# A change to a kernel

A Trainium2 kernel in raw Bass. Each change is traced through the code before it is run; then its result is given, and at the end why.

## The inputs

From the reference program:

~~~python
D_MODEL = 1024
BATCH = 1
SEQ = 256
DEPTH = 2
GRID_W = 64
CTX_LEN = 256
N_MIXERS = 3
D_FF = 4 * D_MODEL
DEEPNORM_ALPHA = (2 * DEPTH) ** 0.25
DEEPNORM_BETA = (8 * DEPTH) ** -0.25
LN_EPS = 1e-5
RMS_EPS = 1e-6
GLA_HEADS = 4
GLA_DK = D_MODEL // 2
GLA_DV = D_MODEL
GLA_HK = GLA_DK // GLA_HEADS
GLA_HV = GLA_DV // GLA_HEADS
GLA_RANK = 16
GLA_GATE_NORM = 16.0
GLA_CHUNK = 64
GLA_IN = 2 * GLA_DK + 2 * GLA_DV + 2 * GLA_RANK
SSD_DI = 2 * D_MODEL
SSD_HEADDIM = 64
SSD_HEADS = SSD_DI // SSD_HEADDIM
SSD_GROUPS = 8
SSD_REP = SSD_HEADS // SSD_GROUPS
SSD_STATE = 128
SSD_CONV = 5
SSD_CHUNK = 64
SSD_GN = SSD_GROUPS * SSD_STATE
SSD_CONV_DIM = SSD_DI + 2 * SSD_GN
SSD_IN = SSD_DI + SSD_CONV_DIM + 2 * SSD_HEADS
HY_ORDER = 2
HY_SHORT = 3
HY_EMB = 33
HY_FW = 64
HY_DECAY_TARGET = 1e-2
HY_FAST_DECAY = 0.3
HY_SLOW_DECAY = 1.5
HY_FILTER_GAIN = 0.05
HEAD_DIM = 64
ROPE_BASE = 10000.0
EPS = 1e-6
NEG_INF = -1e30
Q_BLOCK = 128
NA_HEADS = 8
NA_WIN_R = 8
NA_WIN_C = 16
def setup_inputs(seed=0):
    out = dict(first_inputs(seed))
    for name, value in second_inputs(seed + 1).items():
        if name != "x":
            out[name + "_2"] = value
    return out
def setup_inputs(seed=0):
    import zlib
    import numpy as np
    out = dict(_drawn_inputs(seed))
    spreads = {}
    factors = {'gla_b_a2': 5.122,
     'gla_norm': 8.0,
     'ssd_conv_b': 8.0,
     'ssd_d': 8.0,
     'ssd_norm': 8.0,
     'na_rpb_2': 8.0,
     'na_q_g_2': 8.0,
     'na_k_g_2': 8.0,
     'mla_cq_g_2': 8.0,
     'mla_ckv_g_2': 6.794,
     'mla_q_g_2': 8.0,
     'mla_k_g_2': 8.0,
     'diff_q_g_2': 8.0,
     'diff_k_g_2': 8.0,
     'diff_lk1_2': 5.045,
     'diff_lq2_2': 8.0,
     'diff_lk2_2': 3.063,
     'diff_subln_g_2': 3.768}
    for name, (base, spread) in spreads.items():
        noise = np.random.default_rng([zlib.crc32(name.encode()), seed]).standard_normal(out[name].shape)
        drawn = base * np.exp(spread * noise) if base else spread * noise
        out[name] = __import__('jax').numpy.asarray(drawn.astype(out[name].dtype))
    for name, factor in factors.items():
        out[name] = (out[name] * factor).astype(out[name].dtype)
    return out
~~~

## The kernel

This version passes the check below. Parts that the changes do not touch are left out, as marked.

~~~python
import math
from contextlib import ExitStack
import concourse.bass as bass
from concourse import mybir
from concourse.alu_op_type import AluOpType as ALU
F32 = mybir.dt.float32
F32R = mybir.dt.float32r
U8 = mybir.dt.uint8
ACT = mybir.ActivationFunctionType
AX_X = mybir.AxisListType.X
P = 128
D = 1024
KD = D // P
NCTX = 256
NLAT = 256
T = NCTX + NLAT
TT = T // P
CTX, LAT, ALL = (0, NCTX), (NCTX, T), (0, T)
# ... lines 19 to 25 left out
GH, GDK, GDV = 4, 128, 256
GRANK = 16
GATE_NORM = 16.0
SG, SREP, SHD, SN = 8, 4, 64, 128
SH = SG * SREP
SDI = SH * SHD
# ... lines 32 to 35 left out
NAH, MLH, DFH = 8, 8, 4
MQK, MNOPE, MROPE = 96, 64, 32
# ... lines 38 to 43 left out
VS = KD // VK
FIRST = 3
AHEAD = 2
MIX_BANKS = (1, 2, 3)
LATENT_BANKS = (1, 2)
AM = 2 * SLOT // P
# ... lines 50 to 70 left out
        self.phases = {}
# ... lines 72 to 75 left out
    def sem(self, name):
        if name not in self.sems:
            self.sems[name] = self.ctx.enter_context(self.nc.semaphore(name))
            self.total[name] = self.base[name] = 0
        return self.sems[name]
    def tick(self, name, by=1):
        sem = self.sem(name)
        self.total[name] += by * self.times
        return sem
    def nth(self, name, n):
        self.sem(name)
        return self.base[name] + n
    def all(self, name):
        self.sem(name)
        return self.total[name]
    def stage(self):
        self.base = dict(self.total)
        return self.nc.Block(no_gpsimd_drain=True)
    def plan(self, phase, sources, ends, engine, low=None, banks=BANKS):
        first, t0 = len(self.slots), len(self.tiles)
        for n, (src, kt, w) in enumerate(sources):
# ... lines 97 to 111 left out
                self.release.append(("product_done", len(self.tiles)))
# ... lines 113 to 117 left out
        self.phases[phase] = (first, len(sources), t0, len(self.tiles) - t0)
    def slot(self, n):
        _, kt, w, _ = self.slots[n]
        return self.wslots[:, n % RAW, 0:kt * w].rearrange("p (k w) -> p k w", k=kt)
    def part(self, buffer, n):
        _, kt, w, _ = self.slots[n]
        return buffer[:, (self.round_nth[n] - 1) % RING, 0:kt * w].rearrange("p (k w) -> p k w", k=kt)
    def stream(self, sp, phase, ahead=False):
        first, count, _, _ = self.phases[phase]
        self.load(sp, first + (0 if ahead else count) + RAW - 1)
# ... lines 128 to 141 left out
    def weights_split(self, n):
        return self.sem(f"weights_split_{self.slots[n][3]}"), self.split_nth[n]
# ... lines 144 to 154 left out
    def split_weights(self, engine, name, upto):
        upto = min(upto, len(self.slots) - 1)
        for n in range(self.next_split[name], upto + 1):
            if self.slots[n][3] == name:
                engine.wait_ge(self.sem("weights_rounded"), self.round_nth[n])
                engine.tensor_tensor(self.part(self.wlo_r, n), self.slot(n), self.part(self.whi, n), ALU.subtract)\
                    .then_inc(self.tick(f"weights_split_{name}"), 1)
        self.next_split[name] = max(self.next_split[name], upto + 1)
    def last_slot(self, g):
        return self.tiles[g][0]
    def passes(self, n, cols, parts):
        hi, lo = self.part(self.whi_r, n), self.part(self.wlo_r, n)
        out = []
        for k in range(self.slots[n][1]):
            xh, xl = parts(k)
            out += [(hi[:, k, cols], xh), (hi[:, k, cols], xl), (lo[:, k, cols], xh)]
        return out
# ... lines 172 to 180 left out
    def evacuated(self, g):
        _, engine, nth = self.tiles[g]
        return self.sem(f"evacuated_{engine}"), nth + 1
    def reads_out(self, g):
        return self.tick(f"evacuated_{self.tiles[g][1]}")
    def bank(self, g):
        return self.psum[:, self.banks[g][0], :]
# ... lines 188 to 190 left out
    def product(self, pe, g, out_of, pairs, first=True, last=True, frees=True):
# ... lines 192 to 215 left out
        s0, _, t0, _ = self.phases[phase]
# ... lines 217 to 219 left out
        s0, _, t0, _ = self.phases[phase]
        n, g0 = s0 + s, t0 + s // VS * TT
# ... lines 222 to 228 left out
    def sb(self, stack, name, shape, dt=F32):
        self.names[name] = self.names.get(name, -1) + 1
        if self.names[name]:
            name += f"_{self.names[name]}"
        return stack.enter_context(self.nc.sbuf_tensor(name, shape, dt))
# ... lines 234 to 239 left out
        b.psum = ctx.enter_context(nc.psum_tensor("psum", [P, 8, 512], F32))
# ... lines 241 to 244 left out
        b.H1 = b.sb(ctx, "h1", [P, KD, T])
        b.H2 = b.sb(ctx, "h2", [P, KD, T])
        b.ident = b.sb(ctx, "ident", [P, P])
        b.snake = b.sb(ctx, "snake", [P, P])
        b.ones = b.sb(ctx, "ones", [P, P])
        b.half_ones = b.sb(ctx, "half_ones", [P, P])
        b.cols = b.sb(ctx, "cols", [P, 5, P])
        b.eps = b.sb(ctx, "eps", [P, 2])
        b.mod1 = b.sb(ctx, "mod1", [P, DEPTH, 48, 2])
# ... lines 254 to 273 left out
C_SILU, C_LNG, C_LNB, C_CONVB = (0, 0), (0, 32), (0, 64), (0, 96)
C_NORMG, C_SSDN, C_BADA2, C_GLAN, C_GLAB, C_CQG, C_CKVG, C_SUBLN = \
    (1, 0), (1, 16), (1, 32), (1, 80), (1, 82), (1, 90), (1, 96), (1, 100)
C_NAQ, C_NAK, C_DFQ, C_DFK, C_MLQ, C_MLK, C_LAM = (1, 102), (1, 104), (1, 106), (1, 108), (1, 110), (1, 112), (1, 114)
C_ADAB, C_DTB, C_ALOG = (2, 0), (2, 96), (2, 97)
C_CONVW = (3, 0)
def column(b, where, n, rows=P):
    t = where[0] + (where[1] + n) // P
    j = (where[1] + n) % P
    return b.cols[0:rows, t, j:j + 1]
# ... lines 284 to 326 left out
    z0, g0 = 3744, 5280
    def mix(l, r):
        a, u = g0 + r * D, d["w_br_2"][l, r]
        gate = tiles(d["w_in_2"][l][:, a:a + D], KD)
# ... lines 331 to 352 left out
def ada_step(b, pe, phase, i, bank, own=False):
    s0, _, t0, _ = b.phases[phase]
# ... lines 355 to 362 left out
        ins = pe.matmul(b.psum[32 * q:32 * q + 32, bank, :], b.ada_c[:, blk, k, :],
                        b.slot(n)[:, 0, q % 2 * 512:(q % 2 + 1) * 512], start=k == 0, stop=k == KD - 1,
                        skip_group_check=True)
# ... lines 366 to 371 left out
    before = ADA_ROUND[phase] + r
    act.wait_ge(b.sem("product_done"), g + 1)
# ... lines 374 to 379 left out
        ins = pe.transpose(b.psum[:, bank, t * P:(t + 1) * P], b.ada_flat[:, t * P:(t + 1) * P], b.ident[:])
# ... lines 381 to 388 left out
    bias = b.cols[:, where[0], where[1] + m0:where[1] + m0 + AM].rearrange("p (q t) -> p q t", q=4)
# ... lines 390 to 402 left out
        elif not blk and vec in (2, 5):
# ... lines 404 to 406 left out
    st = ExitStack()
# ... lines 408 to 429 left out
            def _(pool):
                pool.memset(b.ada_c[:], 0.0).then_inc(b.tick("stationary_cleared"), 1)
                pool.memset(rows[:], 0.0).then_inc(b.tick("rows_cleared"), 1)
                pool.memset(b.eps[:, 0:1], LN_EPS / ALPHA ** 2)
                pool.memset(b.eps[:, 1:2], RMS_EPS)
                b.split_weights(pool, "pool", b.phases["gla_a"][0] + RING - 1)
# ... lines 436 to 519 left out
def input_parts(b, st, raw=None):
# ... lines 521 to 528 left out
def modulate_tile(b, dve, l, part, seg, k):
    sh, sc = (0, KD) if part == 0 else (3 * KD, 4 * KD)
    raw_free(b, dve, k)
    for v, (a, e) in enumerate((LAT, CTX)):
        if seg == LAT and v == 1:
            continue
        ins = dve.tensor_scalar(b.raw[:, k % 2, a:e], b.H1[:, k, a:e], b.mod1[:, l, sc + k, v:v + 1],
                                b.mod1[:, l, sh + k, v:v + 1], ALU.mult, ALU.add)
    ins.then_inc(b.tick("modulated"), 1)
def round_input(b, act, k, seg):
    act.wait_ge(b.sem("modulated"), b.nth("modulated", k + 1))
    act.activation(b.UH_r[:, k, seg[0]:seg[1]], b.raw[:, k % 2, seg[0]:seg[1]], ACT.Copy)\
        .then_inc(b.tick("input_rounded"), 1)
def split_input(b, dve, k, seg):
# ... lines 543 to 566 stand in the diff
        b = self.b
        if m < self.late:
            engine.wait_ge(b.sem("centred"), b.nth("centred", m + 1))
        else:
            engine.wait_ge(*b.evacuated(self.g0 + m))
    def tensor_shift(self, pe):
        b = self.b
        pe.wait_ge(*b.evacuated(self.g0))
        pe.matmul(b.psum[:, self.SHIFT, 0:self.n], b.ones[:], self.tile(0), start=True, stop=True)\
            .then_inc(b.tick("mean_spread"), 1)
    def tensor_last(self, pe):
        b = self.b
        def add(bank, src, first):
# ... lines 580 to 590 left out
    def scalar(self, act, m):
# ... lines 592 to 599 left out
        act.activation(self.sq[:, m % self.RING, :], self.tile(m), ACT.Square).then_inc(b.tick("tile_squared"), 1)
    def vector(self, dve):
        b = self.b
        def centre(m):
            dve.tensor_tensor(self.tile(m), self.tile(m), self.shift[:], ALU.subtract).then_inc(b.tick("centred"), 1)
# ... lines 605 to 610 left out
        def add_square(m):
            if m >= 2:
                dve.wait_ge(b.sem("squares_summed"), b.nth("squares_summed", m - 1))
            dve.wait_ge(b.sem("tile_squared"), b.nth("tile_squared", m + 1))
            dve.tensor_tensor(self.acc[:, 1, :], self.sq[:, 0, :] if m == 1 else self.acc[:, 1, :], self.sq[:, m % self.RING, :],
                              ALU.add).then_inc(b.tick("squares_summed"), 1)
        for m in range(KD):
            if m >= self.late:
                centre(m)
# ... lines 620 to 626 stand in the diff
                for j in range(self.late):
                    centre(j)
                for j in range(1, self.late):
                    add_tile(j)
            elif self.late <= m < KD - 1:
                add_tile(m)
def layer_affine(b, act, l, i, seg, k):
    w = (2 * l + i) * KD + k
    x = b.H1[:, k, seg[0]:seg[1]]
    act.activation(x, x, ACT.Identity, bias=column(b, C_LNB, w), scale=column(b, C_LNG, w)).then_inc(b.tick("layer_normed"), 1)
def layer_norm_stage(b, l, i, seg, dst, follow=None):
# ... lines 638 to 640 left out
    MEAN, SUM, SQUARES, RATE = 4, 5, 6, 7
    parts = [(v, x) for v, x in enumerate((LAT, CTX)) if seg == ALL or v == 0]
    w0 = (2 * l + i) * KD
    st = ExitStack()
    with st:
        stat = b.sb(st, "ln_stat", [P, 3, TT])
# ... lines 647 to 651 left out
        with b.stage() as block:
            @block.sync
            def _(sp):
                if follow:
                    b.load(sp, follow[2] + RING + RAW - 1)
            @block.tensor
            def _(pe):
# ... lines 659 to 665 left out
                pe.wait_ge(b.sem("rates_ready"), b.nth("rates_ready", 1))
                spread(RATE, 2).then_inc(b.tick("rate_spread"), 1)
# ... lines 668 to 670 left out
            def _(act):
# ... lines 672 to 679 left out
                for k in range(KD):
                    act.wait_ge(b.sem("scaled"), b.nth("scaled", k + 1))
                    if follow:
                        raw_free(b, act, k)
                        for v, (c, d) in parts:
                            ins = act.activation(b.raw[:, k % 2, c:d], b.H1[:, k, c:d], ACT.Identity,
                                                 bias=gains[:, 1, k, v:v + 1], scale=gains[:, 0, k, v:v + 1])
                        ins.then_inc(b.tick("modulated"), 1)
                        round_input(b, act, k, seg)
                    else:
                        act.activation(dst[:, k, a:e], tile(k), ACT.Identity, bias=column(b, C_LNB, w0 + k),
                                       scale=column(b, C_LNG, w0 + k)).then_inc(b.tick("layer_normed"), 1)
            @block.vector
            def _(dve):
                def centre(k):
                    dve.tensor_tensor(tile(k), tile(k), b.psum[:, MEAN, 0:n], ALU.subtract).then_inc(b.tick("centred"), 1)
                def scale(k):
# ... lines 697 to 701 left out
                dve.tensor_tensor(mm, mu, mu, ALU.mult).then_inc(b.tick("dve_step"), 1)
                dve.wait_ge(b.sem("dve_step"), b.all("dve_step"))
                dve.scalar_tensor_tensor(var, b.psum[:, SQUARES, 0:nt], 1.0 / D, mm, ALU.mult, ALU.subtract)\
                    .then_inc(b.tick("variance_ready"), 1)
                dve.wait_ge(b.sem("deviation_ready"), b.nth("deviation_ready", 1))
# ... lines 707 to 712 left out
                dve.wait_ge(b.sem("rate_spread"), b.nth("rate_spread", 1))
# ... lines 714 to 734 left out
def finish_layer(b, l, seg, dst):
# ... lines 736 to 738 left out
    st = ExitStack()
    with st:
# ... lines 741 to 746 left out
        u0, _, t0, _ = b.phases[f"ffn{l}_up0"]
        sums = LayerSums(b, st, l, 5, seg, b.phases[f"ffn{l}_down1"][2], 2)
# ... lines 749 to 753 left out
            def _(sp):
                for i in range(2):
                    b.stream(sp, f"ffn{l}_up{i}")
                    b.stream(sp, f"ffn{l}_down{i}")
# ... lines 758 to 776 left out
                    act.wait_ge(b.sem("squared"), b.nth("squared", i * HT + j + 1))
# ... lines 778 to 782 left out
                        act.wait_ge(b.sem("product_done"), g + 1)
# ... lines 784 to 823 left out
    st = ExitStack()
# ... lines 825 to 827 left out
        gate = b.sb(st, "gla_gate", [P, KD, T])
# ... lines 829 to 836 left out
    st = ExitStack()
# ... lines 838 to 861 left out
            def _(pool):
                pool.memset(wa[:], 0.0).then_inc(b.tick("padded"), 1)
                pool.memset(reset[:], 1.0).then_inc(b.tick("reset_ready"), 1)
                pool.wait_ge(b.sem("reset_ready"), b.nth("reset_ready", 1))
                pool.memset(reset[:].rearrange("p (c r) -> p c r", r=P)[:, :, 0:1], 0.0).then_inc(b.tick("reset_ready"), 1)
                b.split_weights(pool, "pool", g0 + KD - 1)
# ... lines 868 to 906 left out
                act.wait_ge(b.sem("product_done"), at + 1)
# ... lines 908 to 927 left out
                        act.wait_ge(b.sem("product_done"), g + 1)
# ... lines 929 to 938 left out
                        act.wait_ge(b.sem("product_done"), g + 1)
# ... lines 940 to 943 left out
                    act.wait_ge(b.sem("product_done"), gt + m + 1)
# ... lines 945 to 955 left out
                    dve.wait_ge(b.sem("softplus_ready"), b.nth("softplus_ready", n + 1))
                    dve.scalar_tensor_tensor(le[:, n % 2, :], lx[:, n % 2, :], 0.0, le[:, n % 2, :],
                                                       ALU.min, ALU.subtract).then_inc(b.tick("dve_step"), 1)
                    dve.wait_ge(b.sem("dve_step"), b.all("dve_step"))
# ... lines 960 to 969 left out
def gla_core(b, qT, kT, v, cum, oT):
# ... lines 971 to 978 left out
    st = ExitStack()
    with st:
# ... lines 981 to 994 left out
        OUT, STATE, SCORE, TURNED, ADA = (0, 1), (2, 3), (4, 5), 6, 7
# ... lines 996 to 1014 left out
            def _(sp):
                sp.dma_start(wide_masks, d["c_gla_masks"].rearrange("p (z n k) -> p z n k", z=2, k=P))\
                    .then_inc(b.tick("masks_in", 16), 16)
                sp.dma_start(diag2[:], d["c_diag2"]).then_inc(b.tick("masks_in", 16), 16)
                b.stream(sp, "ada_core")
# ... lines 1020 to 1248 left out
def gla_out(b, oT, gate):
    st = ExitStack()
    with st:
        input_parts(b, st)
        sq = b.sb(st, "gla_sq", [P, 2, T])
        rstd = b.sb(st, "gla_rstd", [P, 2, T])
        sums = LayerSums(b, st, 0, 2, ALL, b.phases["gla_out"][2], FIRST)
        with b.stage() as block:
            w0, _, wt, _ = b.phases["gla_out"]
            @block.sync
            def _(sp):
                b.stream(sp, "gla_out")
# ... lines 1261 to 1264 left out
                        pool.wait_ge(b.sem("square_added"), b.nth("square_added", m - 1))
# ... lines 1266 to 1268 left out
                    pool.wait_ge(b.sem("normed"), b.nth("normed", m + 1))
# ... lines 1270 to 1274 left out
                    pe.wait_ge(b.sem("squared"), b.nth("squared", m + 1))
# ... lines 1276 to 1287 left out
            def _(act):
                b.round_weights(act, w0 + FIRST - 1)
                for h in range(GH):
                    act.wait_ge(b.sem("square_added"), b.nth("square_added", 2 * h + 2))
                    if h >= 2:
                        act.wait_ge(b.sem("normed"), b.nth("normed", 2 * (h - 1)))
                    act.activation(rstd[:, h % 2, :], b.psum[:, 4 + h, :], ACT.Sqrt, bias=b.eps[:, 1:2],
                                         scale=1.0 / GDV).then_inc(b.tick("deviation_ready"), 1)
# ... lines 1296 to 1312 left out
                    dve.wait_ge(b.sem("deviation_ready"), b.nth("deviation_ready", h + 1))
                    dve.reciprocal(rstd[:, h % 2, :], rstd[:, h % 2, :]).then_inc(b.tick("dve_step"), 1)
                    dve.wait_ge(b.sem("dve_step"), b.all("dve_step"))
# ... lines 1316 to 1327 left out
    st = ExitStack()
# ... lines 1329 to 1344 left out
def ssd_project(b, xs, bt, bT, cT, z, s, tok, dskip, rows, pick, unit, hide):
    d = b.dram
    R = 2 * SH
    dx, de, dt, dta, cum, wt, late, raw = (s[0:R, i // 4, (i % 4) * T:(i % 4 + 1) * T] for i in range(8))
    ec, kb = late[:, 0:NLAT], late[:, NLAT:T]
    lat = slice(NCTX, T)
    rows_r, pick_r, unit_r, hide_r = (x[:].bitcast(F32R) for x in (rows, pick, unit, hide))
    NC = 4
    NX, NB = SDI // P, SDI // P + SG
    st = ExitStack()
    with st:
        conv = b.sb(st, "ssd_conv", [P, NC, T])
        input_parts(b, st, conv[:, 0:2, :])
        small = b.sb(st, "ssd_small", [R, 1])
        tri = b.sb(st, "ssd_tri", [P, 2, P])
        d0, _, dtile, _ = b.phases["ssd_dt"]
        z0, _, zt, zn = b.phases["ssd_z"]
        layer_norm_stage(b, 0, 1, ALL, b.H1, (1, 0, d0, dtile, [ALL] + [LAT] * (FIRST - 1)))
        with b.stage() as block:
            x0, _, xt, xn = b.phases["ssd_xbc"]
            @block.sync
            def _(sp):
                sp.dma_start(dskip[:], d["ssd_d"][0:1, :].broadcast_to([P, SH]))\
                    .then_inc(b.tick("scan_constants_in", 16), 16)
                for phase in ("ssd_dt", "ssd_z", "ssd_xbc"):
                    b.stream(sp, phase)
            @block.tensor
            def _(pe):
                for m in range(FIRST - 1, zn):
                    b.products(pe, "ssd_z", m, LAT, b.input(LAT))
                def turn(m):
                    pe.wait_ge(b.sem("activated"), b.nth("activated", m + 1))
                    if m >= 4:
                        pe.wait_ge(b.sem("tokens_copied"), b.nth("tokens_copied", m - 3))
                    for t in range(TT if m < NX else NCTX // P):
                        ins = pe.transpose(b.psum[:, 4 + m % 4, t * P:(t + 1) * P],
                                           conv[:, m % NC, t * P:(t + 1) * P], b.ident[:])
                    ins.then_inc(b.tick("tokens_turned"), 1)
                for m in range(xn):
                    cols = ALL if m < NB else LAT
                    b.products(pe, "ssd_xbc", m, cols, b.input(cols))
                    if 2 <= m < NB + 2:
                        turn(m - 2)
                pe.wait_ge(b.sem("decays_ready"), b.nth("decays_ready", 1))
                pe.wait_ge(b.sem("tokens_copied"), b.nth("tokens_copied", NB))
                for i, (src, t) in enumerate((x, t) for x in (kb, ec, wt) for t in range(2)):
                    ins = pe.transpose(b.psum[:, 4, i * R:(i + 1) * R], src[:, t * P:(t + 1) * P], b.ident[0:R, 0:R])
                ins.then_inc(b.tick("decays_turned"), 1)
            @block.gpsimd
            def _(pool):
                b.split_weights(pool, "pool", x0 + xn - 1)
            @block.scalar
            def _(act):
                def step(*a, **k):
                    act.activation(*a, **k).then_inc(b.tick("act_step"), 1)
                    act.wait_ge(b.sem("act_step"), b.all("act_step"))
# ... lines 1401 to 1421 stand in the diff
                act.activation(rows_r[0:R, :], raw[:, 0:3 * P], ACT.Copy)
                act.activation(wt[:, 0:NCTX], wt[:, 0:NCTX], ACT.Exp, scale=-1.0).then_inc(b.tick("decay_factors"), 1)
                def copy(m):
                    act.wait_ge(b.sem("tokens_turned"), b.nth("tokens_turned", m + 1))
                    n = TT if m < NX else NCTX // P
                    dst = xs[:, :, m * P:(m + 1) * P] if m < NX else bt[:, :, (m - NX) * P:(m - NX + 1) * P]
                    act.activation(dst, b.psum[:, 4 + m % 4, 0:n * P].rearrange("p (t f) -> p t f", t=n), ACT.Copy)\
                        .then_inc(b.tick("tokens_copied"), 1)
                for m in range(xn):
                    b.round_weights(act, b.last_slot(xt + m) + AHEAD)
                    act.wait_ge(*b.evacuated(xt + m))
                    c = conv[:, m % NC, :]
                    if m >= NB:
                        act.activation(cT[:, m - NB, :], c[:, NCTX:T], ACT.Silu).then_inc(b.tick("c_activated"), 1)
# ... lines 1436 to 1442 left out
            def _(dve):
                def step(ins):
                    ins.then_inc(b.tick("dve_step"), 1)
                    dve.wait_ge(b.sem("dve_step"), b.all("dve_step"))
                dve.tensor_tensor_scan(tri[:, 0, :], b.ones[:], b.ident[:], 0.0, ALU.mult, ALU.add)\
                    .then_inc(b.tick("dve_step"), 1)
                step(dve.tensor_tensor_scan(tri[:, 1, ::-1], b.ones[:], b.ident[:, ::-1], 0.0, ALU.mult, ALU.add))
                dve.tensor_scalar(hide_r, tri[:], 1.0, 1e30, ALU.subtract, ALU.mult).then_inc(b.tick("hide_ready"), 1)
                dve.wait_ge(b.sem("softplus_ready"), b.nth("softplus_ready", 1))
# ... lines 1452 to 1454 left out
                for a, e in (CTX, LAT):
                    dve.tensor_tensor_scan(cum[f, a:e], dta[f, a:e], dt[f, a:e], 0.0, ALU.add, ALU.min)\
                        .then_inc(b.tick("dve_step"), 1)
                    back = slice(e - 1, a - 1 if a else None, -1)
                    dve.tensor_tensor_scan(cum[r, back], dta[r, back], dt[r, back], 0.0, ALU.add, ALU.min)\
                        .then_inc(b.tick("dve_step"), 1)
                dve.wait_ge(b.sem("dve_step"), b.all("dve_step"))
# ... lines 1462 to 1471 left out
                def conv_tile(m):
                    dve.wait_ge(b.sem("product_done"), xt + m + 1)
# ... lines 1474 to 1479 left out
                    src = b.bank(xt + m)[:, c0:T].rearrange("p (s t) -> p s t", s=segs)
# ... lines 1481 to 1504 left out
def ssd_core(b, xs, bt, bT, cT, y, s, tok, dskip, rows, pick, unit, hide):
# ... lines 1506 to 1510 left out
    rows_r, pick_r, unit_r, hide_r = (x[:].bitcast(F32R) for x in (rows, pick, unit, hide))
    psum = b.psum[:].rearrange("p b n -> p (b n)")
# ... lines 1513 to 1516 left out
    st = ExitStack()
    with st:
        mixers = b.sb(st, "ssd_work", [P, NE * EW])
        work = mixers[:, 0:4 * SDI].rearrange("p (a n) -> p a n", a=4)
        part = work[:, 3, :]
        vec = b.ada_vec[:].rearrange("p (q t) v -> p q t v", q=4)
        SEGS, SCORE, ADA = 3, 4, (3, 5)
# ... lines 1524 to 1531 left out
        def late(i):
            return b.psum[:, 4 * (i % 2):4 * (i % 2) + 4, :]
        with b.stage() as block:
            @block.sync
            def _(sp):
                b.stream(sp, "ada_scan")
            @block.tensor
            def _(pe):
# ... lines 1540 to 1570 left out
                def segment(g, r, z):
# ... lines 1572 to 1578 left out
                    pe.matmul(o.rearrange("p (a t) -> p a t", t=P)[:, 0:3:2, :], unit_r,
                              hide_r[:, z, :].unsqueeze(1).broadcast_to([P, 2, P]), start=False, stop=True,
                              skip_group_check=True).then_inc(b.tick("row_spread"), 1)
                def mix(g, r):
# ... lines 1583 to 1587 left out
                    for q in range(2):
                        for t in range(2):
                            a = (q if t == 0 else 1 - q) * P
                            ins = pe.matmul(b.psum[:, 6 + g % 2, q * HW + r * SHD:q * HW + (r + 1) * SHD],
                                            main(g)[:, r, t, a:a + P], xs[:, 2 + t, h * SHD:(h + 1) * SHD],
                                            start=r == 0 and q == 0 and t == 0, stop=r == SREP - 1 and q == 1 and t == 1,
                                            skip_group_check=True)
# ... lines 1595 to 1614 left out
            def _(act):
# ... lines 1616 to 1623 left out
                for g in range(SG):
# ... lines 1625 to 1628 left out
                    for r in range(SREP):
                        for z in range(2):
# ... lines 1631 to 1634 left out
                            act.activation(extra(g)[:, r, 1 - z, :], b.psum[:, u % SEGS, NLAT:3 * P], ACT.Exp,
                                           bias=tok[:, 1 - z, h:h + 1]).then_inc(b.tick("decayed"), 1)
# ... lines 1637 to 1664 left out
            def _(dve):
# ... lines 1666 to 1668 left out
                for t in range(2):
                    for z in range(2):
# ... lines 1671 to 1679 left out
                        dve.tensor_tensor(y[:, t, :], y[:, t, :], part, ALU.add).then_inc(b.tick("part_added"), 1)
                dve.wait_ge(b.sem("part_added"), b.nth("part_added", 4))
                for g in range(SG):
# ... lines 1683 to 1685 left out
                    dve.tensor_tensor(m, m, b.psum[:, SCORE, :].unsqueeze(1).broadcast_to([P, SREP, T]), ALU.mult)\
# ... lines 1687 to 1693 left out
    v = y[:, :, g * 256:(g + 1) * 256]
    dve.tensor_tensor(v, v, b.psum[:, 6 + g % 2, :].rearrange("p (t n) -> p t n", t=2), ALU.add)\
        .then_inc(b.tick("mixed_added"), 1)
def ssd_out(b, xs, z, y):
    NF = SDI // P
    yT = xs[:, 2:4, :].rearrange("p a (f t) -> p (a f) t", t=NLAT)
# ... lines 1700 to 1788 stand in the diff
    st = ExitStack()
    with st:
        input_parts(b, st, raw=False)
        o = b.sb(st, "att_o", [P, 3, BW // P, T])
        with ExitStack() as heads:
            qk = b.sb(heads, "att_qk", [P, 2 * BW // P, T])
# ... lines 1795 to 1797 left out
            with ExitStack() as latent:
                n = {"q": qk, "k": b.sb(latent, "mla_k", [P, MLH, T]), "v": m["v"], "z": o[:, 1], "spare": o[:, 2, 0:2]}
                with ExitStack() as ranks:
                    c = {"cq": b.sb(ranks, "mla_cq", [P, 3, T]), "ckv": o[:, 2, 0:2], "kr": o[0:MQK, 2, 2],
                         "rate": b.sb(ranks, "mla_token_rate", [P, 2, TT])}
# ... lines 1803 to 1811 left out
def input_norm(b, l):
    n0, _, g0, _ = b.phases[f"na_qk{l}"]
    cols = LAT if l == DEPTH - 1 else ALL
    st = ExitStack()
    with st:
        sq = b.sb(st, "in_sq", [P, 2, T])
        rstd = b.sb(st, "in_rstd", [P, T])
        b.raw = b.sb(st, "in_raw", [P, 2, T])
        with b.stage() as block:
            @block.sync
            def _(sp):
                b.load(sp, n0 + RING + RAW - 1)
            @block.tensor
            def _(pe):
                for k in range(KD):
                    pe.wait_ge(b.sem("squared"), b.nth("squared", k + 1))
                    pe.matmul(b.psum[:, 4, :], b.ones[:], sq[:, k % 2, :], start=k == 0, stop=k == KD - 1)\
                        .then_inc(b.tick("square_added"), 1)
                b.first_products(pe, n0, g0, [cols] * FIRST)
            @block.scalar
            def _(act):
                for k in range(KD):
                    if k >= 2:
                        act.wait_ge(b.sem("square_added"), b.nth("square_added", k - 1))
                    act.activation(sq[:, k % 2, :], b.H2[:, k, :], ACT.Square).then_inc(b.tick("squared"), 1)
                b.round_weights(act, n0 + RING - 1)
                act.wait_ge(b.sem("square_added"), b.nth("square_added", KD))
# ... lines 1839 to 1844 left out
                dve.wait_ge(b.sem("deviation_ready"), b.nth("deviation_ready", 1))
                dve.reciprocal(rstd[:], rstd[:]).then_inc(b.tick("dve_step"), 1)
                dve.wait_ge(b.sem("dve_step"), b.all("dve_step"))
# ... lines 1848 to 1850 left out
                    dve.tensor_tensor(x, b.H2[:, k, :], rstd[:], ALU.mult).then_inc(b.tick("dve_step"), 1)
                    if k:
                        split_input(b, dve, k - 1, ALL)
                    dve.wait_ge(b.sem("dve_step"), b.all("dve_step"))
# ... lines 1855 to 1860 left out
            def _(pool):
                b.split_weights(pool, "pool", n0 + RING - 1)
def sum_for_norm(b, pe, n, ones, sq, cols):
    rows = ones.shape[0]
    pe.wait_ge(b.sem("squared"), b.nth("squared", n + 1))
    if n >= 2:
        pe.wait_ge(b.sem("deviation_ready"), b.nth("deviation_ready", n - 1))
# ... lines 1868 to 1873 left out
        pool.wait_ge(b.sem("square_added"), b.nth("square_added", n - 1))
    w = cols[1] - cols[0]
    pool.tensor_tensor(sq[0:rows, n % 2, 0:w], x, x, ALU.mult).then_inc(b.tick("squared"), 1)
def deviation_for_norm(b, act, n, rstd, rows, cols, width):
    act.wait_ge(b.sem("square_added"), b.nth("square_added", n + 1))
    if n >= 2:
        act.wait_ge(b.sem("normed"), b.nth("normed", n - 1))
    w = cols[1] - cols[0]
    act.activation(rstd[0:rows, n % 2, 0:w], b.psum[0:rows, 4 + n % 2, 0:w], ACT.Sqrt,
                         bias=b.eps[0:rows, 1:2], scale=1.0 / width).then_inc(b.tick("deviation_ready"), 1)
# ... lines 1884 to 1886 left out
    dve.wait_ge(b.sem("deviation_ready"), b.nth("deviation_ready", n + 1))
    dve.reciprocal(r, r).then_inc(b.tick("dve_step"), 1)
    dve.wait_ge(b.sem("dve_step"), b.all("dve_step"))
    dve.scalar_tensor_tensor(x, x, gain, r, ALU.mult, ALU.mult).then_inc(b.tick("normed"), 1)
# ... lines 1891 to 1928 left out
            def _(sp):
                if rope:
                    sp.dma_start(tab[:], d["c_rope_diff"]).then_inc(b.tick("rope_in", 16), 16)
                    sp.dma_start(turn[:], d["c_turn_diff"]).then_inc(b.tick("rope_in", 16), 16)
                for x in ("qk", "v", "z"):
                    b.stream(sp, f"{kind}_{x}{l}")
            @block.gpsimd
            def _(pool):
                for n in range(8):
                    b.split_weights(pool, "pool", q0 + n + AHEAD)
                    square_for_norm(b, pool, n, qt + n, tile(n), sq, P, cols[n])
                b.split_weights(pool, "pool", z0 + 3 + AHEAD)
# ... lines 1941 to 2050 left out
            def _(sp):
                sp.dma_start(tab[:], d["c_rope_mla"]).then_inc(b.tick("rope_in", 16), 16)
                sp.dma_start(turn[:], d["c_turn_mla"]).then_inc(b.tick("rope_in", 16), 16)
                for y in ("uq", "ukv"):
                    b.stream(sp, f"mla_{y}{l}")
# ... lines 2056 to 2259 left out
def attend_pairs(b, l, r, m, last, fill):
# ... lines 2261 to 2267 left out
    NEAR = 2 * PAIRS if near else 0
    S = fill.steps // N
    marks = fill_marks(N, S)
    OUT, SCORE, TURNED = 0, (4, 5), (6, 7)
# ... lines 2272 to 2524 left out
    def vector(self, dve, a, e):
        b = self.b
        for j in self.finished(a, e):
            if j == 7:
                t = self.seg[0] // P
                dve.wait_ge(b.sem("deviation_ready"), b.nth("deviation_ready", 1))
                dve.tensor_scalar(self.rate[:, 0, t:TT], b.psum[:, 3, t:TT], RMS_EPS / QL, RMS_EPS ** 2, ALU.mult, ALU.add)
                dve.reciprocal(self.rate[:, 1, :], self.rate[:, 1, :]).then_inc(b.tick("rates_ready"), 1)
# ... lines 2533 to 2562 left out
    def scalar(self, act, a, e):
        for t in self.finished(a, e):
            mix_scalar(self.b, act, self.l, self.r, t, self.seg, self.sig)
# ... lines 2566 to 2569 left out
    def vector(self, dve, a, e):
        for t in self.finished(a, e):
            mix_vector(self.b, dve, self.l, self.r, t, self.seg, self.sig, self.y, self.tmp, 0)
# ... lines 2573 to 2639 left out
def attend_maps(b, l, m, last, fill):
# ... lines 2641 to 2646 left out
    SCORE, TURNED, OUT, FLIPPED = (4, 5), 6, 7, 0
# ... lines 2648 to 2667 left out
            def _(sp):
                b.load(sp, fill.end + RAW - 1)
# ... lines 2670 to 2679 left out
                def turn(n):
                    pe.wait_ge(b.sem("maps_combined"), b.nth("maps_combined", n + 1))
                    if n:
                        pe.wait_ge(b.sem("turned_copied"), b.nth("turned_copied", n))
                    for t in range(keys(n) // P):
                        ins = pe.transpose(b.psum[:, TURNED, t * P:(t + 1) * P], prob[:, n % 2, 0, t * P:(t + 1) * P],
                                           b.ident[:])
                    ins.then_inc(b.tick("prob_turned"), 1)
# ... lines 2688 to 2756 left out
            def _(pool):
                fill.pool(pool, 0, fill.steps)
# ... lines 2759 to 2836 left out
            def _(sp):
                b.stream(sp, f"mix{l}_2")
                b.stream(sp, f"merge{l}")
            @block.tensor
            def _(pe):
                for _ in mix_tensor(b, pe, l, 2, seg, oh_r, ol_r, 1):
                    pass
                pe.wait_ge(b.sem("input_split"), b.nth("input_split", KD))
                for j in range(KD):
                    b.products(pe, f"merge{l}", j, seg, b.input(seg))
            @block.scalar
            def _(act):
                round_branch(b, act, o, oh_r, 2, seg)
                for t in range(2 * KD):
                    mix_scalar(b, act, l, 2, t, seg, sig)
                b.round_weights(act, w0 + 1)
                for j in range(KD):
                    act.wait_ge(b.sem("branch_added"), b.nth("branch_added", j + 1))
                    act.activation(b.UH_r[:, j, a:e], y[:, j, a:e], ACT.Copy).then_inc(b.tick("input_rounded"), 1)
                b.round_weights(act, w0 + KD - 1 + AHEAD)
            @block.gpsimd
            def _(pool):
                for t in range(2 * KD):
                    mix_pool(b, pool, l, 2, t, seg, y, tmp)
# ... lines 2861 to 2911 left out
            def _(sp):
                sp.wait_ge(b.sem("output_ready"), b.nth("output_ready", 4))
                sp.dma_start(out[0].rearrange("(t p) n -> p t n", p=P), tok[:]).then_inc(b.tick("stored", 16), 16)
                for name, ap in (dump(b) if dump else {}).items():
                    sp.dma_start(b.dram[name], ap).then_inc(b.tick("stored", 16), 16)
                sp.wait_ge(b.sem("stored"), b.all("stored"))
# ... lines 2918 to 2972 left out
def kernel(**inputs):
# ... lines 2974 to 2980 left out
    dram = {n: nc.dram_tensor(n, a.shape, mybir.dt.from_np(a.dtype), kind="ExternalInput").ap()
# ... lines 2982 to 2985 left out
~~~

## The check

Each version is built for the chip and then run in the instruction-level simulator with its race detector on. The run must end, and the outputs must be finite and agree with the reference within bounds. A version can fail by a data race, a semaphore race, a deadlock, NaN or inf, wrong values, a read of memory that it has not written, or a refusal by the build. The simulator fills memory that was never written with NaN and refuses most reads of bytes that still belong to an earlier tile.

## Change 1, to the kernel above

~~~diff
--- before.py
+++ after.py
@@ -543,24 +543,32 @@
     dve.wait_ge(b.sem("input_rounded"), b.nth("input_rounded", k + 1))
     dve.tensor_tensor(b.UL_r[:, k, seg[0]:seg[1]], b.raw[:, k % 2, seg[0]:seg[1]], b.UH[:, k, seg[0]:seg[1]],
                       ALU.subtract).then_inc(b.tick("input_split"), 1)
-def residual(b, dve, l, gate, seg, g, m):
+def residual(b, dve, l, gate, seg, g, m, rate=None):
     b.split_weights(dve, "dve", b.last_slot(g) + AHEAD)
     dve.wait_ge(b.sem("product_done"), g + 1)
+    src = b.bank(g)
+    if rate is not None:
+        src, (a, e) = rate[1], seg
+        if m:
+            dve.wait_ge(*b.evacuated(g - 1))
+        dve.tensor_tensor(src[:, a:e], b.bank(g)[:, a:e], rate[0], ALU.mult).then_inc(b.tick("dve_step"), 1)
+        dve.wait_ge(b.sem("dve_step"), b.all("dve_step"))
     for v, (a, e) in enumerate((LAT, CTX)):
         if seg == LAT and v == 1:
             continue
-        ins = dve.scalar_tensor_tensor(b.H1[:, m, a:e], b.bank(g)[:, a:e], b.mod1[:, l, gate * KD + m, v:v + 1],
+        ins = dve.scalar_tensor_tensor(b.H1[:, m, a:e], src[:, a:e], b.mod1[:, l, gate * KD + m, v:v + 1],
                                        b.H1[:, m, a:e], ALU.mult, ALU.add)
     ins.then_inc(b.reads_out(g), 1)
 class LayerSums:
     SHIFT, SUM, SQUARES = 4, 5, 6
     RING = 4
-    def __init__(self, b, st, l, gate, seg, g0, late):
+    def __init__(self, b, st, l, gate, seg, g0, late, rate=None):
         self.b, self.l, self.gate, self.seg, self.g0, self.late = b, l, gate, seg, g0, late
         self.n = seg[1] - seg[0]
         self.shift = b.sb(st, "ln_shift", [P, self.n])
         self.sq = b.sb(st, "ln_sq", [P, self.RING, self.n])
         self.acc = b.sb(st, "ln_acc", [P, 2, self.n])
+        self.rate = None if rate is None else (rate[:], b.sb(st, "ln_scaled", [P, T]))
     def tile(self, m):
         return self.b.H1[:, m, self.seg[0]:self.seg[1]]
     def wait_tile(self, engine, m):
@@ -620,7 +628,7 @@
                 for j in range(1, m) if m == self.late else (m - 1,):
                     add_square(j)
                 dve.wait_ge(b.sem("centred"), b.nth("centred", m + 1))
-            residual(b, dve, self.l, self.gate, self.seg, self.g0 + m, m)
+            residual(b, dve, self.l, self.gate, self.seg, self.g0 + m, m, self.rate)
             if m == self.late - 1:
                 dve.wait_ge(b.sem("mean_copied"), b.nth("mean_copied", 1))
                 dve.wait_ge(*b.evacuated(self.g0 + m))
@@ -1401,21 +1409,28 @@
                 b.round_weights(act, d0 + AHEAD)
                 act.wait_ge(b.sem("product_done"), dtile + 1)
                 act.activation(dx[:], b.bank(dtile)[P - R:P, :], ACT.Copy).then_inc(b.reads_out(dtile), 1)
-                act.wait_ge(*b.evacuated(dtile))
-                step(dx[:], dx[:], ACT.Identity, bias=column(b, C_DTB, 0, R))
-                step(de[:], dx[:], ACT.Abs)
-                step(de[:], de[:], ACT.Exp, scale=-1.0)
-                step(small[:], column(b, C_ALOG, 0, R), ACT.Exp)
-                act.activation(de[:], de[:], ACT.Ln, bias=1.0).then_inc(b.tick("softplus_ready"), 1)
-                act.activation(pick_r[0:R, :], b.ident[0:R, 0:R], ACT.Copy)
-                act.activation(pick_r[R:P, :], b.ident[R:P, R:P], ACT.Copy)
-                act.activation(unit_r, b.ident[:], ACT.Copy).then_inc(b.tick("picks_ready"), 1)
+                def softplus(part):
+                    if part == 0:
+                        act.wait_ge(*b.evacuated(dtile))
+                        step(dx[:], dx[:], ACT.Identity, bias=column(b, C_DTB, 0, R))
+                        step(de[:], dx[:], ACT.Abs)
+                        step(de[:], de[:], ACT.Exp, scale=-1.0)
+                        step(small[:], column(b, C_ALOG, 0, R), ACT.Exp)
+                    else:
+                        act.activation(de[:], de[:], ACT.Ln, bias=1.0).then_inc(b.tick("softplus_ready"), 1)
                 for m in range(zn):
                     b.round_weights(act, b.last_slot(zt + m) + AHEAD)
                     act.wait_ge(b.sem("product_done"), zt + m + 1)
                     act.activation(z[:, m, :], b.bank(zt + m)[:, NCTX:T], ACT.Silu).then_inc(b.reads_out(zt + m), 1)
-                    if m % 2:
-                        layer_affine(b, act, 0, 1, LAT, m // 2)
+                    if m == 4:
+                        softplus(0)
+                    elif m == 7:
+                        softplus(1)
+                    elif m >= 8:
+                        layer_affine(b, act, 0, 1, LAT, m - 8)
+                act.activation(pick_r[0:R, :], b.ident[0:R, 0:R], ACT.Copy)
+                act.activation(pick_r[R:P, :], b.ident[R:P, R:P], ACT.Copy)
+                act.activation(unit_r, b.ident[:], ACT.Copy).then_inc(b.tick("picks_ready"), 1)
                 act.wait_ge(b.sem("cum_ready"), b.nth("cum_ready", 1))
                 act.activation(ec, cum[:, lat], ACT.Exp)
                 act.activation(kb, dta[:, lat], ACT.Ln)
@@ -1700,89 +1715,102 @@
     st = ExitStack()
     with st:
         sq = b.sb(st, "ssd_sq", [P, 2, NLAT])
-        rstd = b.sb(st, "ssd_rstd", [P, NLAT])
+        stat = b.sb(st, "ssd_stat", [P, 2])
+        rate = b.sb(st, "ssd_rate", [P, NLAT])
         yh = b.sb(st, "ssd_out_hi", [P, NF, NLAT])
         yl = b.sb(st, "ssd_out_lo", [P, NF, NLAT])
         yh_r, yl_r = yh[:].bitcast(F32R), yl[:].bitcast(F32R)
-        sums = LayerSums(b, st, 1, 2, LAT, b.phases["ssd_out"][2], 2)
-        ssd_out_stage(b, z, y, yT, sq, rstd, yh, yh_r, yl_r, sums)
-def ssd_out_stage(b, z, y, yT, sq, rstd, yh, yh_r, yl_r, sums):
-    NF = SDI // P
-    with b.stage() as block:
-        w0, _, wt, wn = b.phases["ssd_out"]
-        @block.sync
-        def _(sp):
-            b.stream(sp, "ssd_out")
-        @block.tensor
-        def _(pe):
-            def add_square(f):
-                pe.wait_ge(b.sem("squared"), b.nth("squared", f + 1))
-                pe.matmul(b.psum[:, 4, 0:NLAT], b.ones[:], sq[:, f % 2, :], start=f == 0, stop=f == NF - 1)\
-                    .then_inc(b.tick("square_added"), 1)
-            for f in range(NF):
-                if f >= 3:
-                    pe.wait_ge(b.sem("gated"), b.nth("gated", f - 2))
+        sums = LayerSums(b, st, 1, 2, LAT, b.phases["ssd_out"][2], 2, rate)
+        with b.stage() as block:
+            w0, _, wt, wn = b.phases["ssd_out"]
+            SUM, SPREAD = 4, 7
+            @block.sync
+            def _(sp):
+                b.stream(sp, "ssd_out")
+            @block.tensor
+            def _(pe):
+                def turn(f):
+                    if f >= 3:
+                        pe.wait_ge(b.sem("gated"), b.nth("gated", f - 2))
+                    for t in range(2):
+                        ins = pe.transpose(b.psum[:, 5 + f % 3, t * P:(t + 1) * P], y[:, t, f * P:(f + 1) * P], b.ident[:])
+                    ins.then_inc(b.tick("feature_turned"), 1)
+                def passes(s):
+                    k0 = s % 2 * KD
+                    return b.passes(w0 + s, slice(0, P), lambda k: (yh_r[:, k0 + k, :], yl_r[:, k0 + k, :]))
+                def first_product(f):
+                    s, k = f // KD, f % KD
+                    pe.wait_ge(b.sem("output_split"), b.nth("output_split", f + 1))
+                    if k == 0:
+                        pe.wait_ge(*b.weights_split(w0 + s))
+                    b.product(pe, wt, lambda x: x[:, NCTX:T], passes(s)[3 * k:3 * k + 3], first=f == 0, last=f == NF - 1,
+                              frees=k == KD - 1)
+                def add_square(f):
+                    pe.wait_ge(b.sem("squared"), b.nth("squared", f + 1))
+                    for t in range(2):
+                        ins = pe.matmul(b.psum[:, SUM, t:t + 1], sq[:, f % 2, t * P:(t + 1) * P], b.ones[:, 0:1],
+                                        start=f == 0 and t == 0, stop=f == NF - 1 and t == 1, skip_group_check=True)
+                    ins.then_inc(b.tick("square_added"), 1)
+                turn(0)
+                turn(1)
+                for f in range(NF):
+                    if f + 2 < NF:
+                        turn(f + 2)
+                    first_product(f)
+                    add_square(f)
+                pe.wait_ge(b.sem("rates_ready"), b.nth("rates_ready", 1))
                 for t in range(2):
-                    ins = pe.transpose(b.psum[:, 5 + f % 3, t * P:(t + 1) * P], y[:, t, f * P:(f + 1) * P], b.ident[:])
-                ins.then_inc(b.tick("feature_turned"), 1)
-                if f >= 2:
-                    add_square(f - 2)
-            add_square(NF - 2)
-            add_square(NF - 1)
-            for s in range(2 * wn):
-                k0 = s % 2 * KD
-                pe.wait_ge(b.sem("output_split"), b.nth("output_split", k0 + KD))
-                pe.wait_ge(*b.weights_split(w0 + s))
-                b.product(pe, wt + s // 2, lambda x: x[:, NCTX:T],
-                          b.passes(w0 + s, slice(0, P), lambda k: (yh_r[:, k0 + k, :], yl_r[:, k0 + k, :])),
-                          first=s % 2 == 0, last=s % 2 == 1)
-                if s == 3:
-                    sums.tensor_shift(pe)
-            sums.tensor_last(pe)
-        @block.gpsimd
-        def _(pool):
-            for f in range(NF):
-                pool.wait_ge(b.sem("gated"), b.nth("gated", f + 1))
-                if f >= 2:
-                    pool.wait_ge(b.sem("square_added"), b.nth("square_added", f - 1))
-                pool.tensor_tensor(sq[:, f % 2, :], yT[:, f, :], yT[:, f, :], ALU.mult).then_inc(b.tick("squared"), 1)
-        @block.scalar
-        def _(act):
-            b.round_weights(act, w0 + 1)
-            act.wait_ge(b.sem("square_added"), b.nth("square_added", NF))
-            act.activation(rstd[:], b.psum[:, 4, 0:NLAT], ACT.Sqrt, bias=b.eps[:, 1:2], scale=1.0 / SDI)\
-                .then_inc(b.tick("deviation_ready"), 1)
-            for f in range(NF):
-                act.wait_ge(b.sem("normed"), b.nth("normed", f + 1))
-                act.activation(yh_r[:, f, :], yT[:, f, :], ACT.Copy).then_inc(b.tick("output_rounded"), 1)
-            for m in range(wn):
-                b.round_weights(act, b.last_slot(wt + m) + AHEAD)
-                if m:
-                    sums.scalar(act, m - 1)
-            sums.scalar(act, wn - 1)
-        @block.vector
-        def _(dve):
-            def split_output(f):
-                dve.wait_ge(b.sem("output_rounded"), b.nth("output_rounded", f + 1))
-                dve.tensor_tensor(yl_r[:, f, :], yT[:, f, :], yh[:, f, :], ALU.subtract)\
-                    .then_inc(b.tick("output_split"), 1)
-            b.split_weights(dve, "dve", w0 + 1)
-            for f in range(NF):
-                dve.wait_ge(b.sem("feature_turned"), b.nth("feature_turned", f + 1))
-                dve.tensor_tensor(yT[:, f, :], b.psum[:, 5 + f % 3, 0:NLAT], z[:, f, :], ALU.mult)\
-                    .then_inc(b.tick("gated"), 1)
-            dve.wait_ge(b.sem("deviation_ready"), b.nth("deviation_ready", 1))
-            dve.reciprocal(rstd[:], rstd[:]).then_inc(b.tick("dve_step"), 1)
-            dve.wait_ge(b.sem("dve_step"), b.all("dve_step"))
-            dve.wait_ge(b.sem("squared"), b.nth("squared", NF))
-            for f in range(NF):
-                dve.scalar_tensor_tensor(yT[:, f, :], yT[:, f, :], column(b, C_SSDN, f), rstd[:], ALU.mult, ALU.mult)\
-                    .then_inc(b.tick("normed"), 1)
-                if f >= 2:
-                    split_output(f - 2)
-            split_output(NF - 2)
-            split_output(NF - 1)
-            sums.vector(dve)
+                    ins = pe.matmul(b.psum[:, SPREAD, t * P:(t + 1) * P], stat[:, t:t + 1].broadcast_to([P, P]), b.ident[:],
+                                    start=t == 0, stop=t == 1, skip_group_check=True)
+                ins.then_inc(b.tick("rate_spread"), 1)
+                for s in range(2, 2 * wn):
+                    pe.wait_ge(*b.weights_split(w0 + s))
+                    b.product(pe, wt + s // 2, lambda x: x[:, NCTX:T], passes(s), first=s % 2 == 0, last=s % 2 == 1)
+                    if s == 3:
+                        sums.tensor_shift(pe)
+                sums.tensor_last(pe)
+            @block.scalar
+            def _(act):
+                b.round_weights(act, w0 + 1)
+                for f in range(NF):
+                    act.wait_ge(b.sem("gated"), b.nth("gated", f + 1))
+                    act.activation(yh_r[:, f, :], yT[:, f, :], ACT.Copy, scale=column(b, C_SSDN, f))\
+                        .then_inc(b.tick("output_rounded"), 1)
+                    if f >= 2:
+                        act.wait_ge(b.sem("square_added"), b.nth("square_added", f - 1))
+                    act.activation(sq[:, f % 2, :], yT[:, f, :], ACT.Square).then_inc(b.tick("squared"), 1)
+                b.round_weights(act, w0 + 2)
+                act.wait_ge(b.sem("square_added"), b.nth("square_added", NF))
+                act.activation(stat[:], b.psum[:, SUM, 0:2], ACT.Sqrt, bias=b.eps[:, 1:2], scale=1.0 / SDI)\
+                    .then_inc(b.tick("deviation_ready"), 1)
+                b.round_weights(act, b.last_slot(wt) + AHEAD)
+                act.wait_ge(b.sem("rate_spread"), b.nth("rate_spread", 1))
+                act.activation(rate[:], b.psum[:, SPREAD, 0:NLAT], ACT.Copy).then_inc(b.tick("rate_copied"), 1)
+                for m in range(wn):
+                    b.round_weights(act, b.last_slot(wt + m) + AHEAD)
+                    if m:
+                        sums.scalar(act, m - 1)
+                sums.scalar(act, wn - 1)
+            @block.vector
+            def _(dve):
+                def split_output(f):
+                    dve.wait_ge(b.sem("output_rounded"), b.nth("output_rounded", f + 1))
+                    dve.scalar_tensor_tensor(yl_r[:, f, :], yT[:, f, :], column(b, C_SSDN, f), yh[:, f, :], ALU.mult, ALU.subtract)\
+                        .then_inc(b.tick("output_split"), 1)
+                b.split_weights(dve, "dve", w0 + 1)
+                for f in range(NF):
+                    dve.wait_ge(b.sem("feature_turned"), b.nth("feature_turned", f + 1))
+                    dve.tensor_tensor(yT[:, f, :], b.psum[:, 5 + f % 3, 0:NLAT], z[:, f, :], ALU.mult)\
+                        .then_inc(b.tick("gated"), 1)
+                    if f:
+                        split_output(f - 1)
+                split_output(NF - 1)
+                b.split_weights(dve, "dve", w0 + 2)
+                dve.wait_ge(b.sem("deviation_ready"), b.nth("deviation_ready", 1))
+                dve.reciprocal(stat[:], stat[:]).then_inc(b.tick("rates_ready"), 1)
+                b.split_weights(dve, "dve", b.last_slot(wt) + AHEAD)
+                dve.wait_ge(b.sem("rate_copied"), b.nth("rate_copied", 1))
+                sums.vector(dve)
 def attention_layer(b, l):
     last = l == DEPTH - 1
     seg = LAT if last else ALL
~~~

### Trace

1. Hunks in order.
 - `residual` gains `rate`: a multiply from PSUM into `ln_scaled` (`dve_step`), then the old update of H1 from that copy.
 - `LayerSums.__init__` allocates `ln_scaled` [128,512] when a rate is given, and `vector` passes `self.rate`.
 - `ssd_project`, ACT: softplus is cut in two and moved to z trips 4 and 7, `layer_affine` to trips 8..15, and the `picks_ready` copies behind the loop.
 - `ssd_out`: `rstd` becomes `stat` [P,2] and `rate` [P,256]. Squares move from Pool to ACT, and the first output product interleaves with the transposes. Sums go to bank 4 columns 0..1, the spread to bank 7. The rate is applied after the product. The Pool body and `normed` disappear.

2. `residual`, operands. For LAT, `b.bank(g)[:, 256:512]` times `rate[0]`, which is [P,256], goes to `src[:, 256:512]` of a [P,512] tile: the shapes match. The multiply has one PSUM and one SBUF input, within the one-PSUM-input rule for VectorE. The update then reads only SBUF. Other callers get `rate=None` and `src = b.bank(g)`, which is the old code.

3. `residual`, ordering. The Trainium skill (VectorE) states that a same-engine read after write through SBUF can be stale without a semaphore. `dve.wait_ge(b.sem("dve_step"), b.all("dve_step"))` stands between the multiply and the update. Could trip m=1 overwrite `ln_scaled` while update 0 reads it? `dve.wait_ge(*b.evacuated(g - 1))` waits for the increment attached to update m-1. The bank is freed by `b.reads_out(g)` on the update, which starts after the multiply has completed.

4. `ssd_project`, softplus. zn is SDI/P = 16. `dx` is still copied before the loop. At m=4 `act.wait_ge(*b.evacuated(dtile))` is met first by the dtile copy's own increment. The z tiles' later ones come from the same ACT queue, which the skill calls strict FIFO, so a count of nth+1 includes the dtile copy. Each `step` waits on itself, so `de` and `small` are complete before Ln at m=7 raises `softplus_ready`.

5. Can the delay deadlock? DVE stops at `softplus_ready` before any conv tile. ACT reaches trip 7 through z products, whose banks ACT itself frees with `b.reads_out(zt + m)`, and through splits by Pool, which need only ACT's rounding. DVE is not in that chain as printed. `picks_ready` still precedes ACT's `cum_ready` wait. The hidden DVE lines 1452–1454 might read the picks, but even then ACT reaches them without DVE, so no cycle forms.

6. `layer_affine` at m=8..15 has k=m-8, 0..7: eight tiles, once each, as with `m // 2` on odd m. H1 has no other printed reader in that stage; the modulation read it in the preceding stage.

7. `ssd_out`, transposes. Bank is 5+f%3. `turn(f+2)` waits for `gated` ≥ f, meaning tile f-1 has been read, and (f-1)%3 = (f+2)%3. f=1: turn(3) enters bank 5 after tile 0 was gated. f=13: turn(15) enters bank 5 after tile 12.

8. First trips for a cycle. PE issues turn 0, 1, 2, then waits `output_split` ≥ 1. DVE gates 0 and 1, then split 0 waits `output_rounded` ≥ 1. ACT rounds tile 0 after `gated` ≥ 1. PE does product 0 and the sum of square 0. In the middle, product f needs split f, which DVE runs in its trip f+1, needing `feature_turned` ≥ f+2; PE has issued f+3 turns by then. ACT at tile f waits `square_added` ≥ f-1, the sum of tile f-2, so `sq[:, f % 2]` is free. PE's add_square(f-2) needs only square f-2, issued earlier. Last: split 15 follows the loop and f=15 issues no turn. No cycle.

9. First product. `passes(s)[3 * k:3 * k + 3]` picks k's three pairs out of 24. first at f=0, last at f=15, frees at f=7 and 15: one free per slot, as with the old one call per slot. The body of `product` is left out. PE reads `yh_r` from ACT; the order runs through DVE's wait on `output_rounded` before `output_split`.

10. Is the arithmetic kept? `yh` is yT times the `C_SSDN` column and `yl` is (yT·gain) minus `yh`, operand order correct. Copy with a [P,1] pointer scale fits the ScalarE form, which takes scale as a pointer operand. Column indices 16..31 stay below `C_BADA2`. The per-token rate multiplies output columns and commutes with the sum over features. yT is not rewritten, so squares see ungained values as before.

11. Sums. lhsT is `sq` [features, 128 tokens] and rhs `b.ones[:, 0:1]`, giving out[token, t]. Start is set only at f=0, t=0. The skill (PSUM) says this clears the whole bank's bits over the written quadrants, so column 1's first write overwrites and later ones add. Column 0's bit is not cleared again. ACT reads only after `square_added` reaches NF=16.

12. Spread. out[i,j] = Σp stat[p,t]·ident[p,j] = stat[j,t], on every partition. t=1 without start finds clear bits and overwrites. Bank 7's last transpose was f=14, gated before `output_split` 16, which PE waited for. `stat` passes from ACT through `deviation_ready` to the in-place reciprocal, then `rates_ready` to PE; `rate` goes through `rate_spread` and `rate_copied` to DVE.

13. Banks against LayerSums. `tensor_shift` writes bank 4 only after `evacuated(g0)`, which lies behind `rate_copied` and so behind ACT's read of SUM. Banks 5 and 6 were fully gated. Do products share 4..7? The bank list is not printed, but `ssd_project` transposes into 4..7 beside its own products, and LayerSums ran beside these in 4..6.

14. Weight ring. ACT rounds to w0+1, then w0+2 after the f loop, then w0+3; DVE splits in the same order. A release of w0 or w0+1 comes from PE's f=7 and f=15, needing none of the later weights. PE's spread waits for `rates_ready`, behind only the w0+2 split. s=2 finds w0+2 split, s=3 finds w0+3 split.

15. Removed waits. Pool's `gated` and `square_added` waits now stand on ACT. The old `squared` wait before overwriting yT goes with that overwrite. Removed Pool code held no weight split.

16. Space grows by 2 KiB for `ln_scaled` plus the tiny `stat`; the total cannot be formed from the printed lines.

17. Weighing. No fault was found. The riskiest new access is the reuse of `ln_scaled` across residuals, closed by `dve.wait_ge(*b.evacuated(g - 1))` and the `dve_step` wait. What remains is unseen space and the hidden `product` body. The forecast is a pass.

Verdict before the run: it passes the check (chance of passing: 84 in 100).

### Result

The version passed the check. It also gave the right result on a Trainium2 chip.

## Why change 1 passed

A near version failed with a data race:

~~~text
RaceCondition: Single-core race (core 0)
WRITE(ln_scaled) without proper synchronization with prior op READ(ln_scaled) which is DVE instruction #736, but this WRITE is only synchronized with DVE instructions through #735.
[cut]
~~~

From that version to this one:

~~~diff
--- before.py
+++ after.py
@@ -550,4 +550,6 @@
     if rate is not None:
         src, (a, e) = rate[1], seg
+        if m:
+            dve.wait_ge(*b.evacuated(g - 1))
         dve.tensor_tensor(src[:, a:e], b.bank(g)[:, a:e], rate[0], ALU.mult).then_inc(b.tick("dve_step"), 1)
         dve.wait_ge(b.sem("dve_step"), b.all("dve_step"))
~~~

The easiest place to break is the single `ln_scaled` tile that every `residual` call in `ssd_out` reuses. Each call writes `src[:, a:e]` with the multiply and then reads it in the `scalar_tensor_tensor` update of H1. The `dve_step` wait orders the write before that read. It says nothing about the update itself, so the next call's multiply could overwrite bytes still being read.

`if m:` / `dve.wait_ge(*b.evacuated(g - 1))` closes this, because `ins.then_inc(b.reads_out(g), 1)` is attached to the update.

The near version lacks exactly these two lines. Its message reports WRITE(ln_scaled) against READ(ln_scaled) in DVE instruction #736, with synchronization only through #735. Likely #735 is a multiply covered by `dve_step`, #736 is the update behind it, and the write is the next call's multiply. The trip is likely m=1: with `late` 2, the printed lines put no `centred` wait between residuals 0 and 1.

The deciding rule, that program order on DVE does not order a write after an earlier read, comes from the message. The Trainium skill (VectorE) measures only the same-engine read after write. The near version on a chip: not run.

The trace in hindsight. The forecast was right. Step 3 decided it: it asked whether trip m=1 could overwrite `ln_scaled` under update 0, and closed that with `dve.wait_ge(*b.evacuated(g - 1))`, the lines the near version lacks. The recounts hold: 24 pairs per slot, frees at f=7 and f=15, tile 14 last in bank 7, rounding up to w0+3, and 2 KiB for `ln_scaled`. Steps 5, 9, 13 and 14 leaned in part on lines left out: the DVE lines after `softplus_ready`, the body of `product`, the bank list and the slot releases. Step 16 could form no space total. The pass settles that the build found room and that no race or deadlock arose there in the simulator; the chip run gave the right result.

To carry over. When a change adds a single scratch tile that one engine writes and then reads on every call, check for a wait on the previous call's read before the next write; a wait on the previous write does not cover it.
